# A change to a kernel

A Trainium2 kernel in Tile. Each change is traced through the code before it is run; then its result is given, and at the end why.

## The inputs

From the reference program:

~~~python
D_MODEL = 1024
BATCH = 1
SEQ = 1024
DEPTH = 1
N_META = 16
CHUNK = 64
META_PAD = (-N_META) % CHUNK
DN_HEADS = 8
DN_DK = 128
DN_DV = 128
DN_QK = DN_HEADS * DN_DK
DN_VW = DN_HEADS * DN_DV
DN_CONV = 5
SC_WIDTH = 1024
SC_CONV = 3
D_FF = -(-8 * D_MODEL // (3 * 256)) * 256
RMS_EPS = 1e-6
L2_EPS = 1e-6
SPLIT_SIZES = [DN_QK, DN_QK, DN_VW, DN_VW, 2 * DN_HEADS, 2 * DN_HEADS,
               SC_WIDTH, SC_WIDTH, SC_WIDTH, D_MODEL, D_MODEL]
W_IN_COLS = sum(SPLIT_SIZES)
SPLIT_POINTS = list(np.cumsum(SPLIT_SIZES)[:-1].tolist())
kernel_name = "hybrid_deltanet_shortconv_encoder"
_drawn_inputs = setup_inputs
def setup_inputs(seed: int = 0) -> dict:
    key = jax.random.key(seed)
    ks = jax.random.split(key, 20)
    f32 = jnp.float32
    def nrm(k, shape, scale):
        return jax.random.normal(k, shape, f32) * scale
    x = jax.random.normal(ks[0], (BATCH, SEQ, D_MODEL), f32)
    meta_tokens = nrm(ks[1], (N_META, D_MODEL), 1.0)
    norm1_w = 1.0 + nrm(ks[2], (DEPTH, D_MODEL), 0.02)
    w_in = nrm(ks[3], (DEPTH, D_MODEL, W_IN_COLS), D_MODEL ** -0.5)
    dn_conv_w = nrm(ks[4], (DEPTH, DN_CONV, DN_QK * 2 + DN_VW), DN_CONV ** -0.5)
    A_log = jnp.log(jax.random.uniform(ks[5], (DEPTH, 2, DN_HEADS), f32, 1.0, 16.0))
    dt = jnp.exp(jax.random.uniform(ks[6], (DEPTH, 2, DN_HEADS), f32, np.log(1e-3), np.log(1e-1)))
    dt_bias = dt + jnp.log(-jnp.expm1(-dt))
    dn_norm_w = 1.0 + nrm(ks[7], (DEPTH, DN_DV), 0.02)
    sc_conv_w = nrm(ks[8], (DEPTH, SC_CONV, SC_WIDTH), SC_CONV ** -0.5)
    w_branch_dn = nrm(ks[9], (DEPTH, DN_VW, D_MODEL), DN_VW ** -0.5)
    w_branch_sc = nrm(ks[10], (DEPTH, SC_WIDTH, D_MODEL), SC_WIDTH ** -0.5)
    w_out = nrm(ks[11], (DEPTH, D_MODEL, D_MODEL), D_MODEL ** -0.5)
    norm2_w = 1.0 + nrm(ks[12], (DEPTH, D_MODEL), 0.02)
    w_gate_up = nrm(ks[13], (DEPTH, D_MODEL, 2 * D_FF), D_MODEL ** -0.5)
    w_down = nrm(ks[14], (DEPTH, D_FF, D_MODEL), D_FF ** -0.5)
    final_norm_w = 1.0 + nrm(ks[15], (D_MODEL,), 0.02)
    return {"x": x, "meta_tokens": meta_tokens, "norm1_w": norm1_w, "w_in": w_in,
            "dn_conv_w": dn_conv_w, "A_log": A_log, "dt_bias": dt_bias, "dn_norm_w": dn_norm_w,
            "sc_conv_w": sc_conv_w, "w_branch_dn": w_branch_dn, "w_branch_sc": w_branch_sc,
            "w_out": w_out, "norm2_w": norm2_w, "w_gate_up": w_gate_up, "w_down": w_down,
            "final_norm_w": final_norm_w}
def setup_inputs(seed=0):
    import zlib
    import numpy as np
    out = dict(_drawn_inputs(seed))
    spreads = {}
    factors = {'meta_tokens': 3.73,
     'norm1_w': 2.724,
     'dn_norm_w': 29.639,
     'norm2_w': 13.373,
     'final_norm_w': 8.189}
    for name, (base, spread) in spreads.items():
        noise = np.random.default_rng([zlib.crc32(name.encode()), seed]).standard_normal(out[name].shape)
        drawn = base * np.exp(spread * noise) if base else spread * noise
        out[name] = __import__('jax').numpy.asarray(drawn.astype(out[name].dtype))
    for name, factor in factors.items():
        out[name] = (out[name] * factor).astype(out[name].dtype)
    return out
~~~

## The kernel

This version passes the check below. Parts that the changes do not touch are left out, as marked.

~~~python
from contextlib import ExitStack
import concourse.bass as bass
import concourse.tile as tile
from concourse import mybir
from concourse.masks import make_identity
from concourse._compat import with_exitstack
F32 = mybir.dt.float32
F32R = mybir.dt.float32r
I32 = mybir.dt.int32
AF = mybir.ActivationFunctionType
ALU = mybir.AluOpType
PSUM = bass.MemoryType.PSUM
DRAM = bass.MemoryType.DRAM
P = 128
D = 1024
KT = 8
SEQ = 1024
META = 16
L = SEQ + META
C0 = 48
LP = C0 + L
H = 8
NC = 8
# ... lines 24 to 30 left out
def encoder_layer(ctx: ExitStack, tc: tile.TileContext, x, meta, norm1_w, w_in,
# ... lines 32 to 37 left out
    keep = ctx.enter_context(tc.tile_pool(name="keep", bufs=1))
    keep.tile([P, 24], F32, name="pad")
    wp = ctx.enter_context(tc.tile_pool(name="wp", bufs=2))
    ap_ = ctx.enter_context(tc.tile_pool(name="ap", bufs=1))
    ps = ctx.enter_context(tc.tile_pool(name="ps", bufs=3, space=PSUM))
    dr = ctx.enter_context(tc.tile_pool(name="dr", bufs=1, space=DRAM))
    cnt = {"n": 0}
    def uid(s):
        cnt["n"] += 1
        return f"{s}_{cnt['n']}"
    def s4(n=1024):
        return tp.tile([P, 1024], F32, tag="s4", name=uid("s4"), bufs=4)[:, :n]
    def psm():
        return ps.tile([P, 512], F32, tag="m", name=uid("pm"), bufs=3)
# ... lines 52 to 62 stand in the diff
    def transpose(dst, src, n=P):
        nc.tensor.transpose(dst, src, ident[:n, :n])
# ... lines 65 to 68 left out
    def rawtile(shape):
        raw_slots.append(raw_slots.pop(0))
        pool, tag = raw_slots[-1]
        return pool.tile(shape, F32, tag=tag, name=uid("raw"), bufs=1)
    def wtiles(shape):
        return [wp.tile(shape, F32R, tag=g, name=uid(g), bufs=2) for g in ("wh", "wl")]
# ... lines 75 to 109 left out
    def norm_T(t, rs, hn):
# ... lines 111 to 115 left out
        for g in range(2):
            pt = psany().rearrange("p (k t) -> p k t", k=4)
# ... lines 118 to 129 left out
        b22, t1, t2, t3 = (m[:, :, c] for m in m32)
# ... lines 131 to 135 left out
    def turn_T2(c):
        b21h, b21l = (m[:, :, c].bitcast(F32) for m in mov["B21"])
        t2 = m32[2][:, :, c]
# ... lines 139 to 144 left out
    z_d = [dr.tile([P, SEQ], F32, name=f"z_d{i}") for i in range(H)]
    o_d = [dr.tile([P, SEQ], F32, name=f"o_d{i}") for i in range(KT)]
    xn_d = [dr.tile([P, D], F32, name=f"xn_d{i}") for i in range(KT)]
    cols = keep.tile([P, 25], F32, name="cols")
# ... lines 149 to 157 left out
    d1 = ph1.enter_context(tc.tile_pool(name="d1", bufs=1))
# ... lines 159 to 161 left out
    HOP, TOPE, DEP = 200, 370, 127
# ... lines 163 to 165 left out
    T = {"pe": 0.0, "dve": 0.0, "act": 0.0, "pool": 0.0}
    def on(e, ns, ready=0.0):
        T[e] = max(T[e], ready, T["pe"]) + ns
# ... lines 169 to 172 left out
    def V(n, kind=0):
        return on("dve", (68 + 1.042 * n, 130 + 1.042 * n, 130 + 0.52 * n)[kind])
    def A(n):
        return on("act", 144 + 0.834 * n)
    class Job:
        def __init__(self, gen):
            self.gen, self.ready, self.done, self.spent = gen, T["pe"], False, 0.0
        def step(self):
            t0 = T["dve"]
            r = next(self.gen, "end")
            if r == "end":
                self.done = True
# ... lines 185 to 187 left out
    lanes = {"conv": [], "short": [], "fs": [], "norm": []}
    spent = {"conv": 0.0, "short": 0.0, "fs": 0.0, "norm": 0.0}
    def enqueue(lane, gen):
# ... lines 191 to 193 left out
        lanes[lane].append(j)
        return j
    def force(job):
        for q in lanes.values():
            if job in q:
                while not job.done:
                    while not q[0].done:
                        q[0].step()
                    q.pop(0)
    WEIGHT = {"conv": 1.0, "short": 1.0, "fs": 0.33, "norm": 0.1}
    rest = []
    t_h = {n: dr.tile([P, 4, 512], F32, name=f"sum_{n}") for n in ("T1", "T2", "T3", "T4")}
    def block_sums():
        a, b = (d1.tile([P, 2, L], F32, tag="kq", name=uid("tt"), bufs=3).rearrange("p a t -> p (a t)")[:, :2048]
                .rearrange("p (k t) -> p k t", k=4) for _ in range(2))
# ... lines 209 to 215 left out
        for name, t, terms in (
# ... lines 217 to 220 left out
            for k in (slice(0, 2), slice(2, 4)):
                x0 = terms[0]
                x0 = x0[0](x0[1], k, x0[2]) if isinstance(x0, tuple) else x0[:, k]
                for op, *y in terms[1:]:
                    y = y[0](y[1], k, y[2]) if len(y) == 3 else y[0][:, k]
                    nc.vector.tensor_tensor(out=t[:, k], in0=x0, in1=y, op=op)
                    V(1024)
# ... lines 228 to 230 left out
    def pump():
        while T["dve"] <= T["pe"] + 700:
# ... lines 233 to 249 left out
            spent[k] += lanes[k][0].step() * WEIGHT[k]
            if lanes[k][0].done:
# ... lines 252 to 266 left out
    def row_buffer():
        if len(raws) >= 3:
# ... lines 269 to 275 stand in the diff
            while st_["rows"] < h0 + hn + 4:
                yield max(T["pe"], T["dve"]) + 300
            for t in (0, 1, 3, 4):
                nc.vector.scalar_tensor_tensor(out=acc, in0=raw[:, h0 + t:h0 + t + hn], scalar=wc[:, t, col:col + 1],
                                               in1=acc, op0=ALU.mult, op1=ALU.add)
                V(hn, 1)
                yield T["dve"] + DEP
            nc.scalar.activation(acc, acc, AF.Silu)
            on("act", 0, T["dve"] + HOP)
            t = A(hn)
        yield t
    def u_qkv(h, i, w):
        st_ = heads[h]
# ... lines 289 to 291 left out
        for ci, (t0, n) in enumerate(QUERY if i == 1 else QCH):
            po = psm()
            yield from dense_steps(po, w, hx, t0, n, sweep=(h == i == ci == 0))
            if raw is None:
                if i == 0:
                    while freed < h - 2:
                        T["pe"] += 100
                        yield
                    st_["kq"] = d1.tile([P, 2, L], F32, tag="kq", name=uid("kq"), bufs=3)
                    st_["vT"] = d1.tile([P, L], F32, tag="vT", name=uid("vT"), bufs=2)
                dst = (st_["kq"][:, 0], st_["kq"][:, 1], st_["vT"])[i]
# ... lines 303 to 307 left out
            nc.scalar.activation(dst[:, t0:t0 + n], po[:, :n], AF.Copy, scale=wc[:, 2, col:col + 1])
# ... lines 309 to 311 left out
            if ci == 1:
                job = enqueue("conv", conv_job(raw, dst, col, sub, META if i == 1 else 0))
                raws.append(job)
        key = ("tk", "tq", "tv")[i]
        def watch():
            return job.done
        st_[key] = watch
    def short_job(cx, j, ycs):
        for i in range(2):
            yc = half_buffer()
            ycs.append(yc)
            nc.scalar.activation(yc[:, :512], cx[:, 1 + 512 * i:513 + 512 * i], AF.Copy, scale=cols[:, j:j + 1])
            yield A(512)
            for t in range(1, 3):
                nc.vector.scalar_tensor_tensor(out=yc[:, :512], in0=cx[:, 1 + t + 512 * i:1 + t + 512 * i + 512],
                                               scalar=cols[:, 8 * t + j:8 * t + j + 1], in1=yc[:, :512],
                                               op0=ALU.mult, op1=ALU.add)
                V(512, 1)
                yield T["dve"] + DEP
            nc.sync.dma_start(yc_d[j][:, 512 * i:512 * i + 512], yc[:, :512])
    def u_short(j, i, w):
        st_ = shorts[j]
        if i < 2:
            for t0, n in ((14, 322), (336, 320), (656, 384)):
                po = psm()
                yield from dense_steps(po, w, hx, t0, n)
                if "cx" not in st_:
                    st_["cx"] = row_buffer()
                    nc.gpsimd.memset(st_["cx"][:, 1026:1028], 0.0)
                    raws.append(Job(iter(())))
# ... lines 342 to 345 left out
                else:
                    nc.vector.tensor_tensor(out=sl, in0=po[:, :n], in1=sl, op=ALU.mult)
                    V(n)
            if i == 1:
                st_["yc"] = []
                st_["job"] = enqueue("short", short_job(st_["cx"], j, st_["yc"]))
                raws[st_["ri"]] = st_["job"]
            else:
                st_["ri"] = len(raws) - 1
        else:
            force(st_["job"])
            ycs = [half_buffer()[:, :512] for _ in range(2)]
            for i2 in range(2):
                nc.sync.dma_start(ycs[i2], yc_d[j][:, 512 * i2:512 * i2 + 512])
            for i2 in range(2):
                po = psm()
                yield from dense_steps(po, w, hx, META + 512 * i2, 512)
                yc = ycs[i2]
                nc.vector.tensor_tensor(out=yc, in0=po, in1=yc, op=ALU.mult)
                V(512)
                nc.sync.dma_start(p_d[j][:, 512 * i2:512 * i2 + 512], yc)
    def u_z(h, w):
        for i in range(2):
            po = psm()
            yield from dense_steps(po, w, hx, META + 512 * i, 512)
            th = half_buffer()[:, :512]
            nc.scalar.activation(th, po, AF.Silu)
            A(512)
            nc.sync.dma_start(z_d[h][:, 512 * i:512 * i + 512], th)
# ... lines 375 to 377 left out
    def fs_job(h, fN, fP):
        for j in range(31):
# ... lines 380 to 382 left out
            tv = tm[:, :r * n].rearrange("p (r i) -> p r i", r=r)
# ... lines 384 to 397 left out
    lock = {"scan": None}
    def take(who):
        while lock["scan"] is not None:
            yield T["pe"] + 100
        lock["scan"] = who
    def g_decay(h, st_):
        st_["exp"] = {}
        PQ = st_["PQ"] = PQs[h % 2]
# ... lines 406 to 409 left out
        def masked(i):
            nc.vector.tensor_tensor(out=PQ[:, i], in0=PQ[:, i], in1=mask2, op=ALU.add)
            V(256)
        arrived = []
        for i0, i1 in ((0, 6), (6, 8)) if h > 1 else ((0, 8),):
            for i in range(i0, i1):
                while h > 1 and heads[h - 2]["steps"] <= i:
                    yield T["pe"] + 100
                arrived.append(fetch(i))
# ... lines 419 to 423 left out
            yield T["dve"] + HOP
            on("act", LOAD)
            for i in range(i0, i1):
                for d, c in enumerate((i, NC - 1 - i)):
                    hd = d * 8 + h
                    nc.scalar.activation(PQ[:, i, d], PQ[:, i, d], AF.Exp, bias=negG2[:, c, hd:hd + 1])
                    st_["exp"][c, d] = on("act", 295)
            on("act", LOAD)
            yield T["act"]
# ... lines 433 to 442 stand in the diff
        def square(src, dst, p=P):
            jk = dn.tile([P, P], F32, tag="jk", name=uid("jk"))
            nc.scalar.activation(jk[:p], src, AF.Square, accum_out=dst)
            return on("act", 400)
        def tok(c2):
            pt = psd().rearrange("p (c a d) -> p c a d", c=2, a=2)
            for c in range(2):
                for a, s in ((0, kT), (1, qT)):
                    transpose(pt[:, c, a], s[:, cs(2 * c2 + c)])
            return pt, pe(4 * 107)
        pt = psd()
        transpose(pt[:, :P], kT[:, 0:P])
        mm(pt[:, P:P + META], kT[:, 0:P], kT[:, 0:META], start=True, stop=True)
# ... lines 456 to 458 left out
        nc.scalar.copy(kn[:, 8], pt[:, :P])
        A(P)
        square(pt[:META, :P], ssk[:META, 8:9], META)
        Nm = dn.tile([META, META], F32, tag="Nm", name=uid("Nm"), bufs=2)
# ... lines 463 to 466 left out
        for c2 in range(4):
            pt, t = nxt
# ... lines 469 to 494 left out
        NP = st_["NP"] = NPs[h % 2]
        PQ = st_["PQ"]
# ... lines 497 to 501 left out
        for n, c in enumerate(order):
# ... lines 503 to 515 left out
            both = PQf[:, a:b + 1:b - a]
# ... lines 517 to 536 left out
    def g_inv(h, st_):
        NP = st_["NP"]
# ... lines 539 to 554 left out
        yield V(256) - TOPE + DEP
        nc.vector.transpose(fN.rearrange("p i (s x) -> p i s x", s=2),
                            E.rearrange("p d c i -> p i (d c)").unsqueeze(2).broadcast_to([P, 32, 2, 2 * NC]))
        yield V(1024) - TOPE + DEP
        job = enqueue("fs", fs_job(h, fN, fP))
        while not job.done:
            yield T["pe"] + 100
        XT = dn.tile([P, 2, 512], F32, tag="fN", name=uid("XT"))
        Z = XT[:, 0].rearrange("p (d c i) -> p d c i", d=2, c=NC)
        X64 = XT[:, 1].rearrange("p (c i) -> p c i", c=NC)
# ... lines 565 to 567 left out
        yield V(512) - TOPE + DEP
        W = dn.tile([P, 16, 32], F32, tag="fP", name=uid("W")).rearrange("p (d c) i -> p d c i", d=2)
        nc.vector.transpose(W, Z)
        yield V(512) + HOP - TOPE
        yield from take("inv")
        pairs = ((0, 0, 1), (0, 2, 3), (1, 1, 0), (1, 3, 2))
        T2 = dn.tile([P, NC, 32], F32, tag="T2", name=uid("T2"))
        rows_, turned_ = (W, Z), (Z, W)
# ... lines 576 to 582 stand in the diff
        t = pe(1150)
        for d, b in ((0, 2), (0, 3), (1, 0), (1, 1)):
            diag(d, b)
# ... lines 586 to 593 stand in the diff
                if a in (0, 3):
                    mm(px[B(b), c], rows_[d][B(b), d, c], T2[B(b), c], start=True, stop=True)
# ... lines 596 to 600 left out
        nc.vector.tensor_copy(X64[B(1), :, 0:32], px[B(1)])
        nc.vector.tensor_copy(X64[B(2), :, 32:64], px[B(2)])
        t = on("dve", 920)
# ... lines 604 to 615 stand in the diff
        yield pe(1000)
        nc.scalar.mul(T3, pt, -1.0)
        t = A(512)
# ... lines 619 to 625 stand in the diff
        yield pe(1000)
        nc.scalar.copy(NP[lo, :, 0, hi], pp[lo])
        A(512)
# ... lines 629 to 660 stand in the diff
        yield pe(215)
        w = dn.tile([P, P], F32, tag="w0", name=uid("w"))
        nc.vector.tensor_scalar(out=w, in0=bank[:, 0], scalar1=ce[:, 8, 0:1], scalar2=None, op0=ALU.mult)
        yield V(P, 1)
        mm(bank[:, 1], kn[:, 8], w, start=True, stop=True)
        yield pe(215)
        S0 = dn.tile([P, P], F32, tag="S0", name=uid("S"), bufs=2)
        nc.vector.tensor_copy(S0, bank[:, 1])
        yield V(P, 1)
        S = [S0, None]
        seen = set()
        for i in range(NC):
            cd = (i, NC - 1 - i)
            hd = (h, 8 + h)
            act_ = [d for d in range(2) if S[d] is not None]
            near += i == NEAR
            b1, b2 = newbank(), newbank()
            for d in act_:
                mm(b1[:, d], kT[:, cs(cd[d])], S[d], start=True, stop=True)
            t = pe(215 * len(act_))
            for d in act_:
                mm(b2[:, d], qT[:, cs(cd[d])], S[d], start=True, stop=True)
            pe(215 * len(act_))
            yield t
            r0 = [vS[:, cd[0]], vS[:, cd[1]]]
            for d in act_:
                c = cd[d]
                r0[d] = dn.tile([P, P], F32, tag=f"r{d}", name=uid("r0"))
                nc.vector.scalar_tensor_tensor(out=r0[d], in0=b1[:, d], scalar=negEG[:, c, hd[d]:hd[d] + 1], in1=vS[:, c],
# ... lines 690 to 698 stand in the diff
            w = [None, None]
            v2 = [None, None]
            for d in range(2):
                c = cd[d]
                w[d] = dn.tile([P, P], F32, tag=f"w{d}", name=uid("w"))
                nc.scalar.activation(w[d], b1[:, 2 + d], AF.Copy, scale=ce[:, c, d:d + 1])
                t = A(P)
            for d in range(2):
                c = cd[d]
                v2[d] = dn.tile([P, P], F32, tag=f"v2{d}", name=uid("v2"))
                nc.scalar.activation(v2[d], b1[:, 2 + d], AF.Copy, scale=cc[:, c, d:d + 1])
                A(P)
            yield t
            if i < NC - 1:
                for d in range(2):
                    mm(b1[:, d], kn[:, cd[d]], w[d], start=True, stop=True)
                t = pe(430)
            for d in range(2):
                mm(b2[:, 2 + d], PQ[:, i, d], v2[d], start=True, stop=True)
            t2 = pe(430)
            st_["steps"] = i + 1
# ... lines 720 to 730 left out
            else:
                freed += 1
                yield t2
            for d in range(2):
# ... lines 735 to 738 left out
                if d not in act_:
                    nc.scalar.copy(oacc[c], b2[:, 2 + d])
                    A(P)
                    continue
                if first:
                    nc.scalar.activation(oacc[c], b2[:, d], AF.Copy, scale=eg)
                    A(P)
                else:
                    nc.vector.scalar_tensor_tensor(out=oacc[c], in0=b2[:, d], scalar=eg, in1=oacc[c],
                                                   op0=ALU.mult, op1=ALU.add)
                    V(P, 1)
                nc.vector.tensor_tensor(out=oacc[c], in0=b2[:, 2 + d], in1=oacc[c], op=ALU.add)
                V(P)
                if not first:
                    jk = dn.tile([P, P], F32, tag="jk", name=uid("jk"))
# ... lines 754 to 759 stand in the diff
            V(9)
# ... lines 761 to 767 stand in the diff
            yield T["pe"] + 300
# ... lines 769 to 787 stand in the diff
                 for h in range(H) for i, off in enumerate((OK, OQ, OV))]
    fill_units = [(OZ + h * P, lambda w, h=h: u_z(h, w), None, None) for h in range(H)]
    fill_units += [(off + j * P, lambda w, j=j, i=i: u_short(j, i, w), None, i)
                   for j in range(8) for i, off in enumerate((OSC, OSX))]
# ... lines 792 to 798 stand in the diff
    def pick():
        mid = fill_units and fill_units[0][3] == 1
        if qkv_units and qkv_ok() and not (mid and qkv_units[0][3] == 2):
            u = qkv_units.pop(0)
        elif fill_units:
# ... lines 804 to 809 left out
    def split_part(u, i):
        u[3][0] = i + 1
        k = slice(4 * (i // 2), 4 * (i // 2) + 4)
        if i % 2:
            nc.vector.tensor_tensor(out=u[1][1][:, k], in0=u[2][:, k], in1=u[1][0][:, k].bitcast(F32), op=ALU.subtract)
            V(512)
        else:
# ... lines 817 to 823 stand in the diff
            ndec += 1
        h = nnorm
        if h < H and ndec and h < scaled_heads + 3 and not norms and all(k in heads[h] and heads[h][k]() for k in ("tk", "tq")):
            norms.append([g_norm(h, heads[h]), T["dve"] + HOP, h])
            nnorm += 1
        h = nmeta
        if h < H and not metas and heads[h].get("Nm_done"):
            metas.append([g_meta(h, heads[h]), T["dve"] + HOP, h])
            nmeta += 1
        h = ninv
# ... lines 834 to 864 stand in the diff
        warm = st.tile([P, 1], F32, name="warm")
        nc.gpsimd.memset(warm, 0.0)
        nc.scalar.activation(warm, warm, AF.Square)
        baT = d1.tile([P, L], F32, tag="vT", name="baT", bufs=2)[:64]
        wba = st.tile([P, KT, 64], F32R, name="wba")
        raw_ba = st.tile([P, KT, 32], F32, name="wba_raw")
        rows = st.tile([P, 2, P], F32, name="rows")
        wc = c1.tile([P, 5, 24], F32, name="wc")
# ... lines 873 to 879 stand in the diff
            if t == 0:
                nc.sync.dma_start(xs[0][:META], meta)
# ... lines 882 to 884 left out
        def root(t):
            p = size(t)
            nc.scalar.activation(jk[:p], xs[t][:p], AF.Square, scale=RD, accum_out=rss[t][:p, 0:1])
# ... lines 888 to 891 left out
                nc.vector.scalar_tensor_tensor(out=xs[t][:p, c], in0=xs[t][:p, c], scalar=rss[t][:p, 1:2], in1=w1row[:p, c],
                                               op0=ALU.mult, op1=ALU.mult)
# ... lines 894 to 900 stand in the diff
        def part(t, g):
            p = size(t)
            cols_ = slice(C0 + P * t, C0 + P * t + p)
            return banks[t, g], high_tiles[g][:, :, cols_], cols_, p
        def highs(t):
            for g in range(2):
                bank, h_, _, p = part(t, g)
                nc.scalar.copy(h_, bank[:, :, :p])
        def lows(t, g):
            bank, h_, cols_, p = part(t, g)
            for i2, l_ in enumerate(low_tiles[g:1 + 2 * g]):
                k2 = slice(2 * i2, 2 * i2 + l_.shape[1])
                nc.vector.tensor_tensor(out=l_[:, :, cols_], in0=bank[:, k2, :p], in1=h_[:, k2].bitcast(F32), op=ALU.subtract)
        def small_gates(ci):
            t0, n = QCH[ci]
            po = psd()
# ... lines 917 to 922 left out
        def steps(g, n=KT):
# ... lines 924 to 969 left out
        pt = psd()
# ... lines 971 to 1021 left out
        steps(gen0)
        for _ in gen0:
# ... lines 1024 to 1028 left out
        steps(gen1)
        for _ in gen1:
            pass
        small_gates(2)
    beta, negG2, negEG, ed, eGl, eG = (c1.tile([P, 9, 16], F32, name=n) for n in ("beta", "negG2", "negEG", "ed", "eGl", "eG"))
    Dm = c1.tile([META, 8, META], F32, name="Dm")
# ... lines 1035 to 1041 stand in the diff
        nc.sync.dma_start(dtb, dt_bias.rearrange("a b c -> a (b c)").broadcast_to([P, 16]))
        nc.sync.dma_start(alg, A_log.rearrange("a b c -> a (b c)").broadcast_to([P, 16]))
        nc.gpsimd.memset(BA, 0.0)
        gcs = [scratch[:, 1008 + 72 * d:1080 + 72 * d].rearrange("p (h c) -> p h c", h=8) for d in range(2)]
        for gc in gcs:
            nc.gpsimd.memset(gc, 0.0)
        pba = psd()
        pbm = psd()
# ... lines 1050 to 1054 left out
        pv = pba.rearrange("p (c a n) -> p c a n", c=8, a=2)
        nc.scalar.copy(BA[:, 0:8], pv[:, :, 0])
        nc.scalar.copy(BA[:META, 8], pbm[:META, 0:32])
        A(512)
        yield T["act"] + HOP
        nc.vector.tensor_tensor(out=BA[:, 0:8], in0=pv[:, :, 1], in1=BA[:, 0:8], op=ALU.add)
# ... lines 1061 to 1095 left out
        for d in range(2):
            pt = psd().rearrange("p (a n) -> p a n", a=4)
# ... lines 1098 to 1109 left out
            pr = psd()
# ... lines 1111 to 1116 left out
        yield T["act"] + HOP
# ... lines 1118 to 1123 left out
        for h in range(H):
            nc.scalar.activation(Dm[:, h], Dm[:, h], AF.Exp, bias=negG2[:META, 8, h:h + 1])
            A(16)
# ... lines 1127 to 1132 stand in the diff
    def tri(m, diag, up):
        nc.gpsimd.memset(m, 1.0)
# ... lines 1135 to 1148 left out
    meta_inv = [dn.tile([P, P], F32, name=f"meta_inv{i}") for i in range(2)]
# ... lines 1150 to 1152 left out
    decs.append([g_gates(), T["pe"], None])
# ... lines 1154 to 1166 left out
        for n_, _ in enumerate(u[0][1](u[1])):
# ... lines 1168 to 1172 left out
        for _ in g:
            pass
    ph1.close()
    tp = ctx.enter_context(tc.tile_pool(name="tp", bufs=1))
    def big(tag, shape, dtype=F32R):
        return tp.tile(shape, dtype, tag=tag, name=uid(tag))
    mg = [None, None]
    lo, hi = slice(0, 512), slice(512, 1024)
    halves = (lo, hi)
    add = lambda out, a, b: nc.vector.tensor_tensor(out=out, in0=a, in1=b, op=ALU.add)
    slots = {"b0": tp, "b1": tp, "b2": tp, "b3": tp, "mB": tp, "mA": tp, "al0": ap_, "ah0": ap_, "ah1": ap_}
    def pair(tag):
        return slots[tag].tile([P, 4, D], F32, tag=tag, name=uid("pair"))
# ... lines 1186 to 1192 left out
    def halved(pr, k, n):
# ... lines 1194 to 1196 left out
        h_, l_ = (pool.tile([P, D], F32R, tag=g, name=uid(g), bufs=2 if g[0] == "w" else 1) for g in tags)
# ... lines 1198 to 1202 left out
    def seven(pairs, X, Y, tok, evict, between, moving={}, snap=snap, last_first=False):
        p1s = u2s = p5s = None
        ready = []
        for n, (key, bank, first) in enumerate((("A", X, True), ("B", Y, True), ("C", X, False), ("D", Y, True),
# ... lines 1207 to 1209 left out
            for k in range(4):
                h_, l_ = ready.pop(0) if ready else halved(pairs[key], k, 512 if key in moving else D)
# ... lines 1212 to 1247 left out
    def g_block(d, key, r, c):
        block(L_(d, key), w_gate["b" if d is gb else "a"], r, c)
# ... lines 1250 to 1258 left out
    yc = s4(SEQ)
    nc.sync.dma_start(yc, yc_d[7])
    for i in range(2):
        po = psany()
        dense(po, w, hx, C0 + META + 512 * i, 512)
        nc.vector.tensor_tensor(out=yc[:, halves[i]], in0=po, in1=yc[:, halves[i]], op=ALU.mult)
        front.pop(0)()
    nc.sync.dma_start(p_d[7], yc)
    for f in front:
# ... lines 1268 to 1274 stand in the diff
    def pieces(n=4):
        return [t[:, halves[i]] for t in (s4() for _ in range(n // 2)) for i in range(2)]
    def evict_gate(dst):
        def evict(r, half, bank, plus):
            for t in range(4):
                if plus is None:
# ... lines 1281 to 1283 left out
                    nc.scalar.activation(x_, bank[t], AF.Tanh, scale=0.5)
                else:
                    x_ = plus[t]
                    add(x_, bank[t], x_)
# ... lines 1288 to 1293 stand in the diff
        [[], [lambda: by_two(sub, L_(gb, "F"), L_(gb, "B"), L_(gb, "C"))], [], [], []],
        [[lambda: (new(ga, "E", "b2"), g_block(ga, "E", 1, 0), t_block(ga, "E", "T3"))], [], [], [], []],
# ... lines 1296 to 1301 left out
    during_ga = [
# ... lines 1303 to 1309 left out
         [lambda: by_two(sub, R_(sc, "E"), R_(sc, "C"), R_(sc, "E"))],
         [lambda: by_two(sub, L_(sc, "C"), L_(sc, "C"), L_(sc, "E"))], []],
# ... lines 1312 to 1317 stand in the diff
    def sc_late():
        PF, PG = sc["F"], sc["G"] = pair("ah0"), pair("ah1")
        p_block(PF[:, :, hi], 1, 1)
        block(PG[:, :, lo], w_bsc, 1, 1)
    def gate_half(src, j, half, ths):
        if j % 2 == 0:
            ths.append(s4())
        th = ths[-1][:, halves[j % 2]]
        nc.sync.dma_start(th, src[j][:, halves[half]])
        return th
    def evict_sc(r, half, bank, plus):
        ths = []
        for t in range(4):
            th = gate_half(tb_d, 4 * r + t, half, ths)
            if mg[r] is None:
                mg[r] = big(("mA", "mB")[r], [P, 4, SEQ], F32)
            x_ = bank[t]
            if plus is not None:
                x_ = plus[t]
                add(x_, bank[t], x_)
            nc.vector.scalar_tensor_tensor(out=mg[r][:, t, halves[half]], in0=th, scalar=1.0, in1=x_,
# ... lines 1339 to 1393 left out
    seven(dn_, bank_d, bank_m, (1, 0), evict_dn, during_dn, last_first=True)
# ... lines 1395 to 1483 left out
        for o_, a, b in ((b11, b12, b11), (b12, b22, b12), (b22, b22, b11), (b21, b21, b22)):
# ... lines 1485 to 1500 left out
    def operands(a, b, k):
        nonlocal step, rings, early
        if step < 2:
            h_, l_ = wtiles([P, D])
        elif step < 4:
            if early is None:
                early = big("mB", [P, 4, D])
            h_, l_ = (early[:, 2 * (step - 2) + i] for i in range(2))
        else:
            if rings is None:
                rings = eighths([ap_.tile([P, 4, D], F32R, tag=f"ah{i}", name=f"ring_h{i}") for i in range(2)]), eighths(low([D]))
            h_, l_ = (r[step % 8] for r in rings)
# ... lines 1513 to 1532 left out
    third = stationary1(2)
# ... lines 1534 to 1537 left out
    p1_2 = [tp.tile([P, 512], F32, tag="t2", name=uid("t2"), bufs=2) for _ in range(2)]
# ... lines 1539 to 1562 left out
            a11, a21 = (tp.tile([P, 512], F32, tag="t2", name=uid("t2"), bufs=2) for _ in range(2))
# ... lines 1564 to 1592 left out
    wfr = big("w2", [P, D], F32)
    nc.sync.dma_start(wfr, final_w.unsqueeze(0).broadcast_to([P, D]))
    rows2 = big("mA", [P, 4, D], F32)
    rows = [s4(D) for _ in range(4)] + [rows2[:, t] for t in range(4)]
    for t in range(KT):
# ... lines 1598 to 1604 stand in the diff
        mm(bank[t], h_[:, c], h_[:, hi], start=first, stop=False)
        mm(bank[t], h_[:, c], l_[:, hi], start=False, stop=False)
        mm(bank[t], l_[:, c], h_[:, hi], start=False, stop=last)
    def accumulate(t, part, po):
        add(rows[t][:, part], po, rows[t][:, part])
    def finish(t, put_off=False):
        ss = keep.tile([P, 4], F32, tag="ss3", name=uid("ss3"), bufs=2)
        r = rows[t]
        o_ = out[t * P:t * P + P]
        if t < 4:
            nc.scalar.activation(junk[:, 0:D], r, AF.Square, scale=RD, accum_out=ss[:, 0:1])
            rsqrt(ss[:, 2:3], ss[:, 0:1], EPS)
            nc.vector.scalar_tensor_tensor(out=r, in0=r, scalar=ss[:, 2:3], in1=wfr, op0=ALU.mult, op1=ALU.mult)
            nc.sync.dma_start(o_, r)
            return
        nc.scalar.activation(junk[:, D:D + 512], r[:, lo], AF.Square, scale=RD, accum_out=ss[:, 1:2])
        rsqrt(ss[:, 2:3], ss[:, 1:2], half_ss[t])
        w_ = hiw[:, (t - 4) * 512:(t - 3) * 512]
        def rest():
            nc.scalar.activation(w_, w_, AF.Copy, scale=ss[:, 2:3])
# ... lines 1625 to 1631 left out
    def half_step(hl, i, first, last):
        h_, l_ = hl
# ... lines 1634 to 1638 left out
    def finish_last(kept, put_off):
        r, o_ = rows[7], out[7 * P:8 * P]
# ... lines 1641 to 1654 left out
    for n, (a, b, bank) in enumerate((("A11", "B11", bank_x), ("A12", "B21", bank_y), ("S2", "T2", bank_x), ("S1", "T1", bank_y),
                                      ("S3", "T3", bank_x), ("S4", "B22", bank_y), ("A22", "T4", bank_x))):
# ... lines 1657 to 1693 left out
def kernel(**inputs):
# ... lines 1695 to 1700 left out
    for name in _INS:
        a = _np.ascontiguousarray(inputs[name])
        arrays[f"in_{name}_dram"] = a
        args.append(nc.dram_tensor(f"in_{name}_dram", a.shape, mybir.dt.from_np(a.dtype), kind="ExternalInput").ap())
    args.append(nc.dram_tensor("out_0_dram", (1, SEQ, D), F32, kind="ExternalOutput").ap())
# ... lines 1706 to 1709 left out
~~~

## The check

Each version is built for the chip and then run in the instruction-level simulator with its race detector on. The run must end, and the outputs must be finite and agree with the reference within bounds. A version can fail by a data race, a semaphore race, a deadlock, NaN or inf, wrong values, a read of memory that it has not written, or a refusal by the build. The simulator fills memory that was never written with NaN and refuses most reads of bytes that still belong to an earlier tile. Tile gives a tile its slot at its first write; tiles of one tag take their slots in the order in which the code first writes them, while other ready work may be reordered; a deadlock over slots is found when the kernel is built. The race detector takes semaphore waits and drains, with what follows from them, as order. Queue order serves between TensorE's matmuls and transposes, except in the row-tile case below; on another engine it does not order a compute instruction's write after an earlier compute instruction's read, whatever the distance. It also counts as data races, when nothing orders them, two engines on one PSUM bank and 32-partition quadrant, reads included; two matmuls from different row tiles of one tiling mode into one bank and quadrant; and two Pool instructions in which different Q7 cores both read or both write the same 16 partitions, the cores being counted from each operand's start partition. A wait on an engine's compute instruction covers its earlier compute instructions. Most reads of SBUF or PSUM bytes last written under another tensor's name are refused, padding included.

## Change 1, to the kernel above

~~~diff
--- before.py
+++ after.py
@@ -52,11 +52,13 @@
     def psd():
         return ps.tile([P, 512], F32, tag="e", name=uid("pe"), bufs=2)
     def pss():
-        return ps.tile([P, 512], F32, tag="d", name=uid("pd"), bufs=3)
+        return ps.tile([P, 512], F32, tag="d", name=uid("pd"), bufs=2)
+    def psv():
+        return ps.tile([P, 512], F32, tag="v", name=uid("pv"), bufs=1)
     rot = {"i": 0}
     def psany():
         rot["i"] += 1
-        return (psm, psm, psm, psd, psd, pss, pss, pss)[rot["i"] % 8]()
+        return (psm, psm, psm, psd, psd, pss, pss, psv)[rot["i"] % 8]()
     ident = keep.tile([P, P], F32, name="ident")
     make_identity(nc, ident)
     mm = nc.tensor.matmul
@@ -269,7 +271,7 @@
             force(raws[-3])
         return d1.tile([P, 1044], F32, tag="ra", name=uid("ra"), bufs=3)
     def half_buffer():
-        return d1.tile([P, 520], F32, tag="rb", name=uid("rb"), bufs=3)
+        return d1.tile([P, 520], F32, tag="rb", name=uid("rb"), bufs=2)
     def conv_job(raw, dst, col, st_, first):
         for h0, hn in ((first, 520 - first), HALF[1]):
             acc = dst[:, h0:h0 + hn]
@@ -433,10 +435,10 @@
     def g_norm(h, st_):
         kq = st_["kq"]
         kT, qT = kq[:, 0], kq[:, 1]
-        small = dn.tile([P, 9, 12], F32, tag="small", name=uid("small"), bufs=3)
+        small = dn.tile([P, 9, 11], F32, tag="small", name=uid("small"), bufs=3)
         st_["small"] = small
-        ssk, ssq, rk2, ssk1, y, _, sk = (small[:, :, i] for i in range(7))
-        cc, ce = small[:, :, 7:9], small[:, :, 9:11]
+        ssk, ssq, rk2, ssk1, y, sk = (small[:, :, i] for i in range(6))
+        cc, ce = small[:, :, 6:8], small[:, :, 8:10]
         nc.gpsimd.memset(small, 1.0)
         kn = dn.tile([P, 9, P], F32, tag="kn", name=uid("kn"), bufs=3)
         st_["kn"] = kn
@@ -576,7 +578,7 @@
         def diag(d, b):
             nc.scalar.copy(NP[B(b), :, d, B(b)], rows_[d][B(b), d])
             on("act", 415)
-        pt = pss()[:, :256].rearrange("p (c i) -> p c i", c=NC)
+        pt = psv()[:, :256].rearrange("p (c i) -> p c i", c=NC)
         for c in range(NC):
             for d, a, b in pairs:
                 mm(pt[B(b), c], NP[B(a), c, d, B(b)], turned_[d][B(a), d, c], start=True, stop=True)
@@ -586,8 +588,8 @@
         yield t
         nc.scalar.mul(T2, pt, -1.0)
         yield A(256)
-        pp = pss()[:, :256].rearrange("p (c i) -> p c i", c=NC)
-        px = pss()[:, :256].rearrange("p (c i) -> p c i", c=NC)
+        both = psv().rearrange("p (a c i) -> p a c i", a=2, c=NC)
+        pp, px = both[:, 0], both[:, 1]
         for c in range(NC):
             for d, a, b in pairs:
                 mm(pp[B(a), c], T2[B(b), c], rows_[d][B(b), d, c], start=True, stop=True)
@@ -604,12 +606,13 @@
         for d, a, b in pairs:
             nc.scalar.copy(NP[B(a), :, d, B(b)], pp[B(a)])
             on("act", 375)
+        t = max(t, T["act"] + HOP)
         for b in (2, 3):
             diag(1, b)
-        yield max(t, T["act"] + HOP - 1400)
+        yield t
         lo, hi = slice(0, 64), slice(64, 128)
         T3 = XT[:, 0].rearrange("p (c i) -> p c i", c=NC)
-        pt = pss().rearrange("p (c i) -> p c i", c=NC)
+        pt = psv().rearrange("p (c i) -> p c i", c=NC)
         for c in range(NC):
             mm(pt[hi, c], NP[lo, c, 0, hi], X64[lo, c], start=True, stop=True)
             mm(pt[lo, c], NP[hi, c, 1, lo], X64[hi, c], start=True, stop=True)
@@ -619,7 +622,7 @@
         for b in (0, 1):
             diag(0, b)
         yield t
-        pp = pss().rearrange("p (c i) -> p c i", c=NC)
+        pp = psv().rearrange("p (c i) -> p c i", c=NC)
         for c in range(NC):
             mm(pp[lo, c], T3[hi, c], NP[hi, c, 0, hi], start=True, stop=True)
             mm(pp[hi, c], T3[lo, c], NP[lo, c, 1, lo], start=True, stop=True)
@@ -629,32 +632,34 @@
         nc.scalar.copy(NP[hi, :, 1, lo], pp[hi])
         yield A(512) + HOP
         lock["scan"] = None
-    def g_scan(h, st_):
-        nonlocal freed, near, scaled_heads
-        kq, vT, small, kn, NP, PQ = (st_[k] for k in ("kq", "vT", "small", "kn", "NP", "PQ"))
-        kT, qT = kq[:, 0], kq[:, 1]
-        ssk, ssq, rk2, ssk1, y, _, sk = (small[:, :, i] for i in range(7))
-        cc, ce = small[:, :, 7:9], small[:, :, 9:11]
-        sso = small[:, :, 11]
-        vS = dn.tile([P, 9, P], F32, tag="vS", name=uid("vS"))
-        yield from take("scan")
-        def newbank():
-            return pss().rearrange("p (a n) -> p a n", a=4)
-        for grp in ((8, 0, 7), (1, 2, 3), (4, 5, 6)):
-            pt = newbank()
+    def vbank():
+        return psv().rearrange("p (a n) -> p a n", a=4)
+    def g_vals(h, st_):
+        vT, sk = st_["vT"], st_["small"][:, :, 5]
+        for grp, free in (((8, 3, 4), 5), ((2, 5, 1), 7), ((6, 0, 7), 8)):
+            while h and heads[h - 1].get("steps", 0) < free:
+                yield T["pe"] + 100
+            yield from take("vals")
+            pt = vbank()
             for i, c in enumerate(grp):
                 transpose(pt[:, i], vT[:, 0:P] if c == 8 else vT[:, cs(c)])
             yield pe(330)
             for i, c in enumerate(grp):
                 nc.scalar.activation(vS[:, c], pt[:, i], AF.Copy, scale=sk[:, c:c + 1])
                 A(P)
-        lock["scan"] = None
-        yield T["act"] + HOP - 1000
-        while not (st_.get("inverted") and st_.get("learned")):
-            yield T["pe"] + 100
-        yield from take("scan")
+            lock["scan"] = None
+            yield T["act"] + HOP
+    def g_scan(h, st_):
+        nonlocal freed, near
+        kq, small, kn, NP, PQ = (st_[k] for k in ("kq", "small", "kn", "NP", "PQ"))
+        kT, qT = kq[:, 0], kq[:, 1]
+        cc, ce = small[:, :, 6:8], small[:, :, 8:10]
+        sso = small[:, :, 10]
+        st_["steps"] = 0
+        def newbank():
+            return pss().rearrange("p (a n) -> p a n", a=4)
         Pm = st_["Pm"]
-        O = dn.tile([P, NC, P], F32, tag="o", name=uid("o"))
+        O = st_["O"] = dn.tile([P, NC, P], F32, tag="o", name=uid("o"), bufs=2)
         oacc = [O[:, c] for c in range(NC)]
         bank = newbank()
         mm(bank[:, 0], Pm, vS[:, 8], start=True, stop=True)
@@ -690,9 +695,6 @@
                                                op0=ALU.mult, op1=ALU.add)
                 t = V(P, 1)
             yield t
-            if i == NC - 1:
-                zT = vS[:, 0:NC]
-                nc.sync.dma_start(zT, z_d[h].rearrange("p (c t) -> p c t", c=NC))
             for d in range(2):
                 mm(b1[:, 2 + d], NP[:, cd[d], d], r0[d], start=True, stop=True)
             yield pe(430)
@@ -754,6 +756,11 @@
                     nc.scalar.activation(jk, oacc[c], AF.Square, accum_out=sso[:, c:c + 1])
                     on("act", 310)
             yield t
+    def g_out(h, st_):
+        nonlocal scaled_heads
+        small, O = st_["small"], st_["O"]
+        ssq, y, sso = (small[:, :, i] for i in (1, 4, 10))
+        oacc = [O[:, c] for c in range(NC)]
         def norm():
             nc.vector.tensor_scalar(out=ssq, in0=ssq, scalar1=EPS, scalar2=EPS * P, op0=ALU.add, op1=ALU.mult)
             nc.vector.scalar_tensor_tensor(out=sso, in0=sso, scalar=1.0 / P, in1=ssq, op0=ALU.mult, op1=ALU.add)
@@ -761,7 +768,6 @@
             V(9)
             rsqrt(y, sso)
             yield T["dve"] + DEP
-        lock["scan"] = None
         yield T["act"] + HOP
         job = enqueue("norm", norm())
         while not job.done:
@@ -769,19 +775,21 @@
         yield T["dve"] + 2300
         for c4 in range(2):
             oT = O[:, 4 * c4:4 * c4 + 4]
-            pt = newbank()
             for c in range(4):
                 nc.scalar.activation(oacc[4 * c4 + c], oacc[4 * c4 + c], AF.Copy, scale=y[:, 4 * c4 + c:4 * c4 + c + 1])
                 t = A(P)
             scaled_heads += c4
             yield t
+            yield from take("out")
+            pt = vbank()
             for c in range(4):
                 transpose(pt[:, c], oacc[4 * c4 + c])
             yield pe(430)
-            nc.vector.scalar_tensor_tensor(out=oT, in0=pt, scalar=cols[:, 24:25], in1=zT[:, 4 * c4:4 * c4 + 4],
-                                           op0=ALU.mult, op1=ALU.mult)
-            V(512, 1)
+            nc.scalar.activation(oT, pt, AF.Copy, scale=cols[:, 24:25])
+            t = A(512)
+            lock["scan"] = None
             nc.sync.dma_start(o_d[h][:, c4 * 512:(c4 + 1) * 512].rearrange("p (c t) -> p c t", c=4), oT)
+            yield t
     heads = [dict() for _ in range(H)]
     shorts = [dict() for _ in range(8)]
     qkv_units = [(off + h * P, lambda w, h=h, i=i: u_qkv(h, i, w), h, i)
@@ -792,7 +800,7 @@
     fill_units += [(OSB + j * P, lambda w, j=j: u_short(j, 2, w), None, None) for j in range(7)]
     NEAR = 1
     done = freed = near = scaled_heads = 0
-    decs, norms, metas, invs, scans = [], [], [], [], []
+    decs, norms, metas, invs, vals, scans, outs = [], [], [], [], [], [], []
     def qkv_ok():
         h, i = qkv_units[0][2:]
         return h < near + 3 and (i < 2 or h < nscan + 2)
@@ -817,7 +825,7 @@
             nc.scalar.copy(u[1][0][:, k], u[2][:, k])
             A(512)
     def start_streams():
-        nonlocal ndec, nnorm, nmeta, ninv, nscan
+        nonlocal ndec, nnorm, nmeta, ninv, nvals, nscan, nout
         h = ndec
         if h < H and h < freed + 3 and not decs and (h < 2 or "steps" in heads[h - 2]):
             decs.append([g_decay(h, heads[h]), T["dve"] + HOP, h])
@@ -834,31 +842,39 @@
         if h < H and not invs and heads[h].get("normed"):
             invs.append([g_inv(h, heads[h]), T["dve"] + HOP, h])
             ninv += 1
+        h = nvals
+        if h < H and not vals and heads[h].get("sk") and "tv" in heads[h] and heads[h]["tv"]():
+            vals.append([g_vals(h, heads[h]), T["dve"] + HOP, h])
+            nvals += 1
         h = nscan
-        if h < H and not scans and heads[h].get("sk") and "tv" in heads[h] and heads[h]["tv"]():
-            scans.append([g_scan(h, heads[h]), T["dve"] + HOP, h])
+        if h < H and not scans and all(heads[h].get(k) for k in ("inverted", "learned", "valued")):
+            scans.append([g_scan(h, heads[h]), T["pe"], h])
             nscan += 1
             if nscan == H:
                 rest.append(block_sums())
+        h = nout
+        if h < H and not outs and heads[h].get("scanned"):
+            outs.append([g_out(h, heads[h]), T["pe"], h])
+            nout += 1
     def run_streams():
         nonlocal done
         again = True
         while again:
             again = False
-            for q in (scans, invs, metas, norms, decs):
+            for q in (scans, vals, invs, metas, outs, norms, decs):
                 if q and q[0][1] <= T["pe"]:
                     again = True
                     r = next(q[0][0], None)
                     if r is None:
                         h = q.pop(0)[2]
-                        if q is scans:
-                            done += 1
-                        elif q is not decs:
-                            heads[h]["inverted" if q is invs else "learned" if q is metas else "normed"] = True
+                        done += q is outs
+                        for q_, what in ((scans, "scanned"), (vals, "valued"), (invs, "inverted"), (metas, "learned"), (norms, "normed")):
+                            if q is q_:
+                                heads[h][what] = True
                     else:
                         q[0][1] = r
             start_streams()
-    ndec = nnorm = nmeta = ninv = nscan = 0
+    ndec = nnorm = nmeta = ninv = nvals = nscan = nout = 0
     ph1.enter_context(tc.manual_schedule())
     with tc.tile_pool(name="st", bufs=1) as st:
         w1row = st.tile([P, D], F32, name="w1row")
@@ -873,7 +889,7 @@
         xs = [st.tile([P, D], F32, name=f"xr{t}") for t in range(9)]
         jk = st.tile([P, D], F32, name="jk_first")
         rss = [st.tile([P, 2], F32, name=f"rs{t}") for t in range(9)]
-        banks = {}
+        banks, turns = {}, {"i": 0}
         def size(t):
             return P if t < 8 else META
         def load(t):
@@ -894,7 +910,9 @@
         def turned(t):
             p = size(t)
             for g in range(2):
-                bank = banks[t, g] = (psd() if g and t < 2 else pss()).rearrange("p (k t) -> p k t", k=4)
+                third = psd if g and t < 2 else (pss, pss, psv)[turns["i"] % 3]
+                turns["i"] += third is not psd
+                bank = banks[t, g] = third().rearrange("p (k t) -> p k t", k=4)
                 for k in range(4):
                     kk = 4 * g + k
                     transpose(bank[:, k, :p], xs[t][:p, kk * P:(kk + 1) * P], p)
@@ -1035,7 +1053,7 @@
     grow = dr.tile([8, 9, 2, P], F32, name="grow")
     def g_gates():
         small_v = lambda: on("dve", 240)
-        scratch = dn.tile([P, 9, P], F32, tag="vS", name=uid("scratch")).rearrange("p a b -> p (a b)")
+        scratch = vS.rearrange("p a b -> p (a b)")
         BA = scratch[:, 0:288].rearrange("p (c n) -> p c n", c=9)
         a_, e_, z_, z2, sr = (scratch[:, 288 + 144 * i:432 + 144 * i].rearrange("p (c n) -> p c n", c=9) for i in range(5))
         dtb, alg = (c1.tile([P, 16], F32, name=n) for n in ("dtb", "alg"))
@@ -1127,6 +1145,7 @@
             if h % 2:
                 yield T["act"]
     dn = ph1.enter_context(tc.tile_pool(name="dn", bufs=1))
+    vS = dn.tile([P, 9, P], F32, name="vS")
     NPs, PQs = ([dn.tile([P, NC, 2, P], F32, name=f"{n}{i}") for i in range(2)] for n in ("NP", "PQ"))
     tris = NPs[0].rearrange("p c d i -> p (c d) i")
     mask2 = c1.tile([P, 2, P], F32, name="mask2")
@@ -1268,7 +1287,7 @@
         f()
     raw_slots.extend((tp, f"raw{i}") for i in range(2))
     bank_m = [psm(), psm(), psm(), psd()]
-    bank_d = [psd(), pss(), pss(), pss()]
+    bank_d = [psd(), pss(), pss(), psv()]
     def states(r, half):
         c = slice(C0 + META + 512 * half, C0 + META + 512 * half + 512)
         return lambda k: tuple(x[4 * r + k][:, c] for x in hx)
@@ -1288,6 +1307,14 @@
                     nc.scalar.activation(x_, x_, AF.Tanh, scale=0.5)
                 nc.sync.dma_start(dst[4 * r + t][:, halves[half]], x_)
         return evict
+    def times_z(j):
+        o_ = big("w2", [P, D], F32)
+        nc.sync.dma_start(o_, o_d[j])
+        for h_ in halves:
+            z_ = tp.tile([P, 512], F32, tag="t2", name=uid("t2"), bufs=2)
+            nc.sync.dma_start(z_, z_d[j][:, h_])
+            nc.vector.tensor_tensor(out=o_[:, h_], in0=o_[:, h_], in1=z_, op=ALU.mult)
+        nc.sync.dma_start(o_d[j], o_)
     during_gb = [
         [[], [], [], [], []],
         [[lambda: (new(ga, "A", "b0"), g_block(ga, "A", 0, 0))], [], [], [], []],
@@ -1312,6 +1339,8 @@
         [[lambda: (new(sc, "B", "b1"), block(L_(sc, "B"), w_bsc, 0, 1), p_block(R_(sc, "B"), 1, 0))],
          [lambda: by_two(add, R_(sc, "C"), R_(sc, "E"), R_(sc, "A"))],
          [lambda: by_two(add, L_(sc, "D"), L_(sc, "C"), L_(sc, "A"))], [], []]]
+    for j in range(H):
+        during_gb[1 + j // 2][2 + 2 * (j % 2)].append(lambda j=j: times_z(j))
     for d, X, Y, dst, during in ((gb, bank_m, bank_d, tb_d, during_gb), (ga, bank_d, bank_m, ta_d, during_ga)):
         seven(d, X, Y, (0, 1), evict_gate(dst), during, {"A": states(0, 0), "B": states(1, 0), "F": states(1, 1)},
               lambda n: pieces())
@@ -1598,7 +1627,7 @@
         nc.sync.dma_start(rows[t], xn_d[t])
     hiw, junk = (t.rearrange("p k c -> p (k c)") for t in (big("b1", [P, 4, 512], F32), big("b2", [P, 4, 512], F32)))
     us = big("b3", [P, 4, 512], F32)
-    bank_x, bank_y = [psm(), psm(), psm(), psd()], [psd(), pss(), pss(), pss()]
+    bank_x, bank_y = [psm(), psm(), psm(), psd()], [psd(), pss(), pss(), psv()]
     def tile_step(bank, hl, t, first, last):
         h_, l_ = hl
         c = slice(t * P, t * P + P)
~~~

### Trace

1. Hunks in order.
- PSUM tags: `d` goes from 3 to 2 bufs, new tag `v` has 1 buf, `psany` ends in `psv`.
- `half_buffer`: tag `rb` goes from 3 to 2 bufs.
- `g_norm`: `small` goes from 12 to 11 columns; `sk`=5, `cc`=6:8, `ce`=8:10.
- `g_inv`: first `pt` from `psv`; `pp` and `px` become halves of one `psv` tile; a yield time changes; later `pt` and `pp` from `psv`.
- `g_vals` split from `g_scan`: transposes into `vbank()`, writes `vS`. The scan drops the lock, `sso`=10, `O` gets 2 bufs.
- The `zT` load is removed from the scan.
- `g_out` split off: `vbank()` under the lock, ScalarE copy with `scale=cols[:, 24:25]`.
- Stream lists `vals` and `outs`, flags `valued` and `scanned`.
- Start-up `banks` rotate over `pss, pss, psv`.
- `vS` becomes one named tile, also the scratch of `g_gates`.
- `bank_d` and `bank_y` end in `psv()`.
- `times_z`: tags `w2`, `t2`, rewrites `o_d[j]`, hooked into `during_gb`.

2. PSUM total. m 3 + e 2 + d 2 + v 1 = 8 tiles of 512 fp32, which is 8 banks. `bank_m` with `bank_d` takes m×3, e×2, d×2, v×1, exactly the slots present. The start-up rotation d, d, v hands out three banks in the same cyclic order as the old three-slot tag.

3. SBUF per partition. `rb` −2080 B, `small` −108 B before padding, `O` +4096 B, `vS` 4608 B as before. The growth is about 2 KiB; the total cannot be formed, since pool lines are left out. `w2` (4096 B) and `t2` (2048 B × 2) are existing tags of `tp` at the printed sizes.

4. Columns of `small`. `g_norm` has ssk 0, ssq 1, rk2 2, ssk1 3, y 4, sk 5. `g_vals` reads column 5, `g_scan` 6:8, 8:10 and 10, `g_out` 1, 4 and 10. All agree, and `memset(small, 1.0)` writes every byte first.

5. `both` in `g_inv`. `psv().rearrange("p (a c i) -> p a c i", a=2, c=NC)` gives i = 512/16 = 32: `pp` is columns 0:256 and `px` columns 256:512 of one bank. The definition of `B` is left out; four indices over 128 partitions and `T2` of shape `[P, NC, 32]` make each a 32-partition block. The operands' start partition is the row tile, the output's is the quadrant. For c = 0:
- (0,0,1): `mm(pp[B(a), c], T2[B(b), c], rows_[d][B(b), d, c])` writes quadrant 0 from row tile 1. As a = 0, `mm(px[B(b), c], rows_[d][B(b), d, c], T2[B(b), c])` writes quadrant 1 from row tile 1.
- (0,2,3): `pp` quadrant 2 from row tile 3.
- (1,1,0): `pp` quadrant 1 from row tile 0.
- (1,3,2): `pp` quadrant 3 from row tile 2; as a = 3, `px` quadrant 2 from row tile 2.
Trips c = 4 and c = 7 repeat this at columns 128 and 224 of each half.

6. Do two row tiles now meet in one bank and quadrant? Quadrant 1 receives row tile 1 (`px`) and, two matmuls later, row tile 0 (`pp`). Quadrant 2 receives row tile 3 (`pp`) and row tile 2 (`px`). All are 32×32 matmuls, one tiling mode. Before the change `pp` and `px` were two live tiles in two banks, each quadrant fed by a single row tile. Between these matmuls there is only TensorE queue order: all of them read `T2` and `rows_`, finished before the loop, so no wait falls inside it, and Tile adds none between two TensorE writes. The Trainium skill, "PSUM — Partial Sum Buffer", states that different row tiles cannot access one bank at the same time and that two such writes into one bank and quadrant raise the collision or give wrong sums. The check excludes row tiles from queue order. This is a data race, at c = 0 of head 0, on every schedule.

7. Readers of `both`. VectorE copies `px[B(1)]` and `px[B(2)]`; ScalarE copies `pp[B(a)]` in all four quadrants. Two engines share quadrants 1 and 2, but within one tensor Tile serializes same-bank pairs of two engines, so that pair is ordered.

8. Other `psv` tiles of `g_inv`. First `pt`: quadrant b from row tile a, mapping 1←0, 3←2, 0←1, 2←3, one source each. Second `pt`: `hi` from `lo`, `lo` from `hi`. Reuse of the one slot: `pt` is read by `nc.scalar.mul(T2, pt, -1.0)` before `both` is written, and the writers of `both` need `T2` anyway. The second `pt` needs `X64`, a product of the VectorE readers of `both`. `g_inv`, `g_vals` and `g_out` each allocate after `take` and trace their last reader before `lock["scan"] = None`, so no cycle forms over tag `v`.

9. Tag `d` with two slots. Only the scan uses it in that phase. `bank` is last read by `tensor_copy(S0, bank[:, 1])`; trip 0 takes the other slot for `b1` and the freed one for `b2`. Trips 1 to 7 reuse both after the previous trip's readers, all traced earlier.

10. `vS` overwritten by head h while head h−1 scans. Trip i reads chunks i and 7−i. Chunk 8 is read before trip 0; 3 and 4 last at i = 4 (steps 5); 2 and 5 at i = 5, 1 at i = 6 (steps 7); 0 and 7 at i = 7 (steps 8). The thresholds 5, 7, 8 cover each group, and `st_["steps"] = i + 1` stands after the trip's reads of `vS` and `r0`. For head 0, `g_norm` needs `ndec` nonzero, which needs `decs` empty, so `g_gates` has finished with the scratch. All nine chunks are written under the name `vS` before `valued` lets the scan start.

11. Tag `rb` with two slots. `u_short` with i = 2 writes two `ycs` by DMA and reads them only after `dense_steps`. `force(st_["job"])` finishes job j and those ahead of it. At j = 0, `short_job` of j = 7 may still be queued; a third `half_buffer()` written in that window would wait for `ycs[0]`, whose VectorE reader is traced later than the job's own VectorE steps. That would be a slot deadlock at build. Whether job 7 is finished by then depends on `pump` and the unit loop, which are left out, so this stays a possibility only.

12. `g_out` and `times_z`. ScalarE reads PSUM `pt` into SBUF `oT` with a `[P, 1]` scale, legal operands. The factor z moved: j = 0 goes to `during_gb[1][2]`, j = 3 to `[2][4]`, j = 7 to `[4][4]`, inside lists of five. `o_d[j]` is written by `g_out` in both halves and `z_d[j]` by `u_z` before these loads; they are pool tiles, so the load and the store back are ordered through `o_`. The product o·w·z is unchanged, provided the later readers of `o_d`, in the left-out lines before `seven(dn_, ...)`, follow `gb`.

13. Weighing. The row-tile conflict of step 6 follows from printed lines and holds on every schedule. The `rb` deadlock of step 11 and a space overflow in step 3 would come earlier, at build, but neither is shown by the printed code. The forecast is a failure by a PSUM bank conflict between the `pp` and `px` matmuls in `g_inv` of head 0.

Verdict before the run: it fails with a data race (chance of passing: 6 in 100).

### Result

The version deadlocked.

~~~text
DeadlockException: Deadlock detected!
Tile pair_2109_13009 (needed by I-13014, InstDMACopy from kernel.py::1206) is waiting for a slot of tag 'ah1' of pool 'ap' (bufs=1); all of that tag's slots are held by hTh1_138.
Tile rb_1630_10303 (needed by I-10304, InstActivation from kernel.py::325) is waiting for a slot of tag 'rb' of pool 'd1' (bufs=2); all of that tag's slots are held by rb_1627_10295, rb_1628_10296.
If the tiles on a line above must be live at the same time, raise bufs= for their tag or give some of them another tag.
  line 1735, in kernel: with _tile.TileContext(nc) as tc:
~~~

## Trying a fix

Step 11: `rb_1627` and `rb_1628` are the two `ycs`, holding both slots of `rb`; `rb_1630` is the queued `short_job`'s `yc`. The `ah1` line likely follows. `u_short` must hold one buffer. Step 6's hidden row-tile conflict also needs `px` in another bank.

~~~diff
--- before.py
+++ after.py
@@ -357,11 +357,9 @@
         else:
             force(st_["job"])
-            ycs = [half_buffer()[:, :512] for _ in range(2)]
             for i2 in range(2):
-                nc.sync.dma_start(ycs[i2], yc_d[j][:, 512 * i2:512 * i2 + 512])
-            for i2 in range(2):
+                yc = half_buffer()[:, :512]
+                nc.sync.dma_start(yc, yc_d[j][:, 512 * i2:512 * i2 + 512])
                 po = psm()
                 yield from dense_steps(po, w, hx, META + 512 * i2, 512)
-                yc = ycs[i2]
                 nc.vector.tensor_tensor(out=yc, in0=po, in1=yc, op=ALU.mult)
                 V(512)
@@ -589,6 +587,6 @@
         nc.scalar.mul(T2, pt, -1.0)
         yield A(256)
-        both = psv().rearrange("p (a c i) -> p a c i", a=2, c=NC)
-        pp, px = both[:, 0], both[:, 1]
+        pp = psv()[:, :256].rearrange("p (c i) -> p c i", c=NC)
+        px = psm()[:, :256].rearrange("p (c i) -> p c i", c=NC)
         for c in range(NC):
             for d, a, b in pairs:
~~~

Across `dense_steps` the unit now holds one `rb` buffer and the active `short_job` at most one, so two slots serve. `pp` and `px` get separate banks, each quadrant fed by one row tile. Tag `m` has three slots; `px` and the unit's `po` need two, so a cycle there is unlikely. SBUF use is unchanged. Left-out holders of `m`, the SBUF total and the rewritten `o_d` remain risks; a pass is somewhat more likely than not. Chance of passing: 70 in 100.

The patched version passed the check.

The run confirms the two edits together, in the simulator and not on a chip. Holding one buffer at a time cures the deadlock and keeps `bufs=2`; it gives up issuing both `yc_d` loads ahead of the first product. Moving `px` to tag `m` gives up part of the change's packing of `g_inv` into `v`. No run tested that hunk alone, so step 6's race is unproven by a run.

## Why change 1 failed

Tiles of one tag that are live together need as many slots, and a slot frees only after its tile's last use. The message gives the rule. Before the change, the third slot of `rb` protected the same lines: `force(st_["job"])` leaves later short jobs in the queue, and one may take its own buffer while `u_short` holds two.

The last use of a held buffer, the product and its store, is traced after `dense_steps`, likely behind the blocked job's own VectorE steps.

On a chip. The build stops while the instructions are being ordered, so no program exists and nothing reaches a chip.

The trace in hindsight. Step 11 described this deadlock and then dropped it: "so this stays a possibility only". Step 13 added "neither is shown by the printed code" and ranked a simulator race above a fault met at build. Step 11 left open whether the short lane still held a job, and the forecast of step 13 then took it that the window would not open.

The printed `fill_units` pointed the other way. `u_short(7, 1)`, which enqueues the last `short_job`, is the fill unit directly before `u_short(0, 2)`, whose `force` reaches job 0 and those ahead of it. `pump` advances lanes only while `T["dve"] <= T["pe"] + 700`. Two `ycs` plus one job tile make 3, exactly the old `bufs=3`. The exact timing lies in left-out lines, but no printed line closed the window. Step 11 named only job 7; the message does not say which job blocked.

Steps 5 and 6 recount correctly: quadrant 1 gets row tiles 1 and 0, quadrant 2 gets 3 and 2. The build stopped before that race could be met, and the patched version puts `pp` and `px` in separate banks, so no run shows it.

To carry over. When a change lowers `bufs` of a tag that several interleaved generators allocate from, count the most tiles live at once, including those of queued jobs that no `force` has finished. If that count can exceed the new `bufs`, ask whether each holder's last use can run without the waiting tile's work. If it can, the waiting tile is only delayed. If it stands behind that work, in data or in the queue of an engine whose order is fixed (here by `tc.manual_schedule()`), and no line closes the window, expect the slot deadlock at build, ahead of any race in the simulator.
